# A change to a kernel

A Trainium2 kernel in raw Bass. Each change is traced through the code before it is run; then its result is given, and at the end why.

## The inputs

From the reference program:

~~~python
D_MODEL = 1024
BATCH = 1
SEQ = 512
DEPTH = 2
BRANCH_W = D_MODEL // 2
N_BRANCHES = 3
POOL_WINDOWS = (2, 4, 8, 16)
POOL_GROUPS = 4
POOL_GROUP_W = BRANCH_W // POOL_GROUPS
RET_HEADS = 4
RET_HEAD_DIM = BRANCH_W // RET_HEADS
RET_CHUNK = 128
ROPE_BASE = 10000.0
RWKV_HEAD_DIM = 64
RWKV_HEADS = BRANCH_W // RWKV_HEAD_DIM
RWKV_W_LORA = 64
RWKV_A_LORA = 64
RWKV_SHIFT_W = 3 * BRANCH_W + RWKV_W_LORA + RWKV_A_LORA
IN_SPLIT_SIZES = (BRANCH_W, BRANCH_W, BRANCH_W, BRANCH_W, BRANCH_W, BRANCH_W,
                  RWKV_SHIFT_W, BRANCH_W, N_BRANCHES * D_MODEL)
D_IN = sum(IN_SPLIT_SIZES)
NORM_EPS = 1e-6
RET_NORM_EPS = 1e-5
RWKV_NORM_EPS = 64e-5
DEPTH_2 = 1
HEAD_DIM = 64
N_HEADS_DIL = 8
N_HEADS_FOX = 8
D_DIL = N_HEADS_DIL * HEAD_DIM
D_FOX = N_HEADS_FOX * HEAD_DIM
D_MIX = D_DIL + D_FOX
D_IN_2 = 3 * D_DIL + 3 * D_FOX + N_HEADS_FOX
DILATED_BRANCHES = ((128, 1), (512, 4), (2048, 16))
SEG = 128
BLOCK_Q = 128
N_BUCKETS = 32
MAX_DISTANCE = 2048
def setup_inputs(seed=0):
    out = dict(first_inputs(seed))
    for name, value in second_inputs(seed + 1).items():
        if name != "x":
            out[name + "_2"] = value
    return out
def setup_inputs(seed=0):
    import zlib
    import numpy as np
    out = dict(_drawn_inputs(seed))
    spreads = {}
    factors = {'ret_norm_g': 3.015,
     'rwkv_w2': 4.266,
     'rwkv_a0': 3.454,
     'rwkv_ln_w': 3.297,
     'rwkv_ln_b': 8.0,
     'out_norm_dil_2': 3.667,
     'out_norm_fox_2': 2.961,
     'ffn_norm_2': 3.028,
     'b_router_group_2': 4.818,
     'b_router_expert_2': 8.0,
     'final_norm_2': 2.722}
    for name, (base, spread) in spreads.items():
        noise = np.random.default_rng([zlib.crc32(name.encode()), seed]).standard_normal(out[name].shape)
        drawn = base * np.exp(spread * noise) if base else spread * noise
        out[name] = __import__('jax').numpy.asarray(drawn.astype(out[name].dtype))
    for name, factor in factors.items():
        out[name] = (out[name] * factor).astype(out[name].dtype)
    return out
~~~

## The kernel

This version passes the check below. Parts that the changes do not touch are left out, as marked.

~~~python
import math
from contextlib import ExitStack
import numpy as np
import concourse.bass as bass
from concourse import mybir
F32 = mybir.dt.float32
FR = mybir.dt.float32r
I32 = mybir.dt.int32
ALU = mybir.AluOpType
ACT = mybir.ActivationFunctionType
AX_X = mybir.AxisListType.X
P = 128
T = 512
NT = T // P
D = 1024
KD = D // P
W = 512
CW = W // P
LAYERS = 2
RET_H, RET_D = 4, 128
RW_H, RW_D = 8, 64
WINDOWS = (2, 4, 8, 16)
RMS_EPS = 1e-6
# ... lines 24 to 27 left out
SUB = 32
# ... lines 29 to 32 left out
HD = 64
ATT_SCALE = HD ** -0.5
# ... lines 35 to 48 left out
FIRST, LAYER_B = {}, 0
# ... lines 50 to 80 left out
def constants():
# ... lines 82 to 94 left out
    scale = RET_D ** -0.5
# ... lines 96 to 123 left out
def program(nc, ada, wstream, lparams, gparams, consts, distances, experts, last_norm, x_in, pos_in, out):
    with ExitStack() as ctx:
# ... lines 126 to 131 left out
        def r(a):
            return bass.AP(tensor=one_pass[a.tensor.name], offset=a.offset, ap=a.ap)
        SEM, PER, given = {}, {}, {}
# ... lines 135 to 141 left out
        wmem = sb("wmem", [P, 2 * RING, CHUNK], split=True)
        xT = sb("xT", [P, KD, T], split=True)
        hT = sb("hT", [P, KD, T], split=True)
        h_hi = sb("h_hi", [P, KD, T], split=True)
# ... lines 146 to 149 left out
        br_pool = sb("br_pool", [P, CW, T], split=True)
# ... lines 151 to 153 left out
        w_sb, u_sb = wu_sb[:, 0:T], wu_sb[:, T:2 * T]
# ... lines 155 to 165 left out
        hvar = sb("hvar", [P, 32])
# ... lines 167 to 179 left out
        banks = ctx.enter_context(nc.psum_tensor("banks", [P, 8, T], F32))
# ... lines 181 to 183 left out
        def glob(name, c=None):
            a, b = GCOL[name]
            return gpar[:, a:b] if c is None else gpar[:, a + c:a + c + 1]
        def con(name, c=None):
            a, b = CCOL[name]
            return cst[:, a:b] if c is None else cst[:, a + c:a + c + 1]
        ident = con("ident")
        SL = [slots[:, i] for i in range(9)]
# ... lines 192 to 212 left out
        k_tail, o_tok, br_ret, o_sq = X1, V_, X2, G_
# ... lines 214 to 221 left out
        jobs = []
        def job(name, drained, k):
            jobs.append((name, drained, k))
# ... lines 225 to 246 left out
        for i, what in enumerate("vbk"):
# ... lines 248 to 272 left out
        for i, what in enumerate("qkv"):
# ... lines 274 to 307 left out
        JOB = {name: j for j, (name, _, _) in enumerate(jobs)}
        full_of = lambda name: ("bank_full", JOB[name] + 1)
# ... lines 310 to 356 left out
        def landed(engine, b, base=0):
# ... lines 358 to 367 left out
        FIRST_STEPS = KD + 1
# ... lines 369 to 419 left out
        def setup_scalar(act):
            act.wait_ge(SEM["glob_loaded"], 16)
            nc.scalar.activation(c_act[:, :], glob("c"), ACT.Silu).then_inc(SEM["c_ready"], 1)
            act.wait_ge(SEM["x_loaded"], 16)
            for k in range(KD):
                nc.scalar.activation(hT[:, k, :], xT[:, k, :], ACT.Square).then_inc(SEM["first_sq"], 1)
            act.wait_ge(SEM["const_loaded"], 16)
            act.wait_ge(SEM["first_sum"], 1)
            nc.scalar.activation(rstd[:, :], banks[:, 1], ACT.Sqrt, bias=con("eps")).then_inc(SEM["first_root"], 1)
# ... lines 429 to 438 left out
        def setup_vector(dve):
# ... lines 440 to 466 left out
            for i, b in enumerate(BY_DVE):
                if i == 3:
                    dve.wait_ge(SEM["first_root"], 1)
                    v.reciprocal(rstd[:, :], rstd[:, :]).then_inc(SEM["first_rstd"], 1)
                dve.wait_ge(SEM[f"ada_loaded{b}"], 16)
                at = FIRST_STEPS * i
                for k in range(KD):
# ... lines 474 to 476 left out
                    else:
                        dve.wait_ge(SEM["first_step"], at + k - 1)
                        ins = v.scalar_tensor_tensor(acc, w_k, c_k, acc, ALU.mult, ALU.add)
                    ins.then_inc(SEM["first_step"], 1)
                dve.wait_ge(SEM["first_step"], at + KD)
# ... lines 482 to 485 left out
            v.tensor_tensor(mods[:, 8:24], banks[:, 0, 0:16], glob("b_first"), ALU.add).then_inc(SEM["first_mods"], 1)
            dve.wait_ge(SEM["first_mods"], 1)
            v.scalar_tensor_tensor(mods[:, 24:32], mods[:, 16:24], 1.0, glob("norm_first"), ALU.add, ALU.mult).then_inc(SEM["first_mods"], 1)
        def layer_sync(sp, L):
            def after(name, k):
                sp.wait_ge(SEM[name], L * PER[name] + k)
# ... lines 492 to 527 left out
            at = FIRST["merge"] + 6
            for cp in range(1, KD // 2):
                for j in range(ADA_PER):
# ... lines 531 to 533 left out
                    at = to
# ... lines 535 to 539 left out
        def layer_tensor(pe, L):
            state_ = {"job": 0}
            def after(name, k=None):
                pe.wait_ge(SEM[name], L * PER[name] + (PER[name] if k is None else k))
            def open_bank(name):
                j = state_["job"]
                assert jobs[j][0] == name, (name, jobs[j])
                if j >= 8 or L > 0:
                    drained, k = jobs[j - 8][1:]
                    after(drained, k if j >= 8 else k - PER[drained])
                state_["job"] = j + 1
                return banks[:, (L * NJ + j) % 8]
            def full(mm):
                inc(mm, "bank_full")
            def weights(b):
                after("w_split", split_count(b))
                return [w.rearrange("p (k n) -> p k n", k=KD) for w in chunk(b)]
            def whole(b):
                return landed(pe, b, L * PER[f"wload{b % RING}"])
            def feature_job(name, b):
                w, o = weights(b), open_bank(name)
                for k in range(KD):
                    for i, (lhs, rhs) in enumerate(products(w, (h_hi, hT))):
                        mm = nc.tensor.matmul(o, r(lhs[:, k, :]), r(rhs[:, k, :]),
                                              start=(k == 0 and i == 0), stop=(k == KD - 1 and i == 2))
                full(mm)
# ... lines 566 to 568 left out
            def project_tok(prefix, parts=range(2)):
                for b in parts:
                    o = [open_bank(f"{prefix}{b}{tp}") for tp in range(2)]
                    for half in range(2):
                        at = FIRST[prefix] + 2 * b + half
# ... lines 574 to 635 left out
            for n in range(NT):
                o = [open_bank(f"dg{n}{e}") for e in range(2)]
                for c in range(CW):
                    for e in range(2):
                        half = slice(64 * e, 64 * e + 64)
# ... lines 641 to 796 left out
            for cp in range(KD // 2):
                first = FIRST["merge"] + 9 * cp
# ... lines 799 to 835 left out
        def layer_scalar(act, L):
            def after(name, k=None):
                act.wait_ge(SEM[name], L * PER[name] + (PER[name] if k is None else k))
            def bank(name):
                after("bank_full", JOB[name] + 1)
                return banks[:, (L * NJ + JOB[name]) % 8]
            shift = mods_mem[:, L % 2, 8:16]
            def high(b, l=L):
                if b >= LAYER_B:
                    b, l = b - LAYER_B, L + 1
                if l == LAYERS:
                    w = landed(act, b, 16 * LAYERS * LAYER_B // RING)
                    nc.scalar.activation(r(chunk(b)[0]), w, ACT.Copy).then_inc(SEM["a_high"], 1)
# ... lines 849 to 898 left out
            for n in range(NT):
                o = [bank(f"dg{n}{e}") for e in range(2)]
                j = (L * NJ + JOB[f"dg{n}0"]) % 8
                for k in range(SUBS):
                    rows = slice(k * SUB, k * SUB + SUB)
# ... lines 904 to 937 left out
            def ret_copies(z, what, b):
                at = FIRST[f"ret{what}"] + 2 * b
# ... lines 940 to 963 left out
            for cp in range(KD // 2):
                first = FIRST["merge"] + 9 * cp
# ... lines 966 to 995 left out
        def layer_vector(dve, L):
            v = nc.vector
            def after(name, k=None):
                dve.wait_ge(SEM[name], L * PER[name] + (PER[name] if k is None else k))
            def bank(name):
                after("bank_full", JOB[name] + 1)
                return banks[:, (L * NJ + JOB[name]) % 8]
            done = {}
            def step(ins, name):
                inc(ins, name)
                done[name] = done.get(name, 0) + 1
                after(name, done[name])
# ... lines 1008 to 1083 left out
            for i in range(SUB - 1):
                rows, rest = i + 1, SUB - 1 - i
# ... lines 1086 to 1220 left out
            def modulation_sums(cp):
                at = 8 * (cp - 1)
                step(v.tensor_tensor(mods[:, at:at + 8], bank(f"ada{cp}")[:, 0:8], stage[:, at:at + 8], ALU.add), "mods_step")
            for cp in range(KD // 2):
# ... lines 1225 to 1231 left out
                for cc in range(2):
                    c = 2 * cp + cc
                    for n in range(3):
# ... lines 1235 to 1237 left out
                        part = (mT[:, c, :], w_sb[:, :], u_sb[:, :])[n]
# ... lines 1239 to 1257 left out
        def layer_gpsimd(pool, L):
            g = nc.gpsimd
            def after(name, k):
                pool.wait_ge(SEM[name], L * PER[name] + k)
# ... lines 1262 to 1268 left out
            def step(ins):
                inc(ins, "pool_step")
                count[0] += 1
                after("pool_step", count[0])
# ... lines 1273 to 1298 left out
            for n in range(NT):
# ... lines 1300 to 1303 left out
                for k in range(SUBS):
                    rows = slice(k * SUB, k * SUB + SUB)
# ... lines 1306 to 1310 left out
            if L == LAYERS - 1:
                for b in range(RING):
                    pool.wait_ge(SEM["a_high"], b + 1)
                    hi, lo = chunk(b)
                    g.tensor_tensor(r(lo), lo, r(hi), ALU.subtract).then_inc(SEM["a_split"], 1)
# ... lines 1316 to 1341 left out
        assert numbers == list(range(numbers[0], numbers[-1] + 1))
        nc.sync.sem_clear(range(numbers[0], numbers[-1] + 1))
        nc.all_engine_barrier()
        layer_ctx.close()
# ... lines 1346 to 1367 stand in the diff
            for n in range(NT):
                for i in range(2):
                    job(f"{what}{n}{i}", done, n + 1)
        RB = 6
        JOB = {name: j for j, (name, _, _) in enumerate(jobs)}
        DRAIN = {name: (sem_name, k) for name, sem_name, k in jobs}
        att_jobs = list(jobs)
        full_of = lambda name: ("att_full", JOB[name] + 1)
        chunk_used = []
        for kind in range(2):
            chunk_used += [full_of(f"{w}{c}") for w in (("qd", "kd"), ("qf", "kf"))[kind] for c in range(CW)]
            for b in range(2):
                chunk_used += [("half_read", 2 * kind + b + 1), full_of(f"v{'df'[kind]}{2 * b + 1}")]
        chunk_used += [full_of(f"ao{c}") for c in range(KD)]
        assert len(chunk_used) == ATT_B
# ... lines 1383 to 1389 stand in the diff
            sem(name)
        qd, kd, vd, qf, kf, vf = SL[:6]
        o_tok = [SL[6], SL[7]]
        bias_d = [SL[8][:, h, :] for h in range(4)] + [br_pool[:, h, :] for h in range(4)]
        bias_pair = [m[:, h:h + 2, :] for m in (SL[8], br_pool) for h in (0, 2)]
        neg_c = gm_mem[:, :].rearrange("p (h t) -> p h t", h=FOX_H)
        w_f = state[:, 0, :].rearrange("p (i n) -> p i n", i=2)
        w_fk = [w_f[:, i].rearrange("p (k h) -> p k h", k=KD) for i in range(2)]
        att_stat = cosT[:, :, :].rearrange("p a b -> p (a b)")[:, 0:4 * DIL_H * NT].rearrange("p (s i) -> p s i", s=2)
        squares_mem = slots[:, 6:8].rearrange("p s c t -> p (s c) t")
# ... lines 1400 to 1406 stand in the diff
        x_rows = h_hi[:, :, :].rearrange("p k t -> p (k t)").rearrange("p (n d) -> p n d", n=NT)
        n_max, n_sum = att_stat[:, 0, :], att_stat[:, 1, :]
        rstd_tok = hsum[:, 0:NT]
        PAIRS = TOP_K * NT
        flat_pool = br_pool[:, :, :].rearrange("p c t -> p (c t)")
        taken = [0]
        def cut(*dims):
            at, n = taken[0], math.prod(dims)
            taken[0] = at + n
# ... lines 1416 to 1433 left out
        BLK_W = KD // 2 * 2 * FF
# ... lines 1435 to 1448 left out
        def load_block(sp, j):
            kind, e = stream[j]
            at = "abd".index(kind) * BLK_W
            sp.dma_start(raw[j % NRAW], experts[e, :, at:at + BLK_W]).then_inc(SEM[f"raw_loaded{j % NRAW}"], 16)
        rows = hT[:, :, :].rearrange("p k t -> p (k t)")
# ... lines 1454 to 1485 left out
        def further(engine, body, last=None):
# ... lines 1487 to 1507 left out
        with nc.Block() as block:
            @block.sync
            def _(sp):
# ... lines 1511 to 1514 left out
                sp.dma_start(dil_rows.rearrange("h (p y) -> h p y", y=DIL_ROW),
                             dil_once.unsqueeze(1).broadcast_to([DIL_H, P, DIL_ROW])).then_inc(SEM["dr_spread"], 16)
                for b in range(RING, OUT + RING):
# ... lines 1518 to 1523 left out
                    if b == CW + DIL_H + 1:
# ... lines 1525 to 1527 left out
                        sp.dma_start(gm_mem[:, :], negc_once.rearrange("h t -> (h t)").unsqueeze(0).broadcast_to([P, FOX_H * T])) \
                          .then_inc(SEM["negc_loaded"], 16)
                for b in range(OUT + RING, ATT_B):
                    load_chunk(b)
                sp.wait_ge(SEM["pv_step"], len(pairs))
                for j in range(EARLY):
                    load_block(sp, j)
                sp.wait_ge(SEM["att_full"], JOB[f"ot{KD - 1}"] + 1)
                for j in range(EARLY, LATER):
                    load_block(sp, j)
                for n in range(NT):
                    sp.wait_ge(SEM["h_tok"], n + 1)
                    sp.dma_start(h_rows_dram[n * P:n * P + P], h_rows[:, n, :]).then_inc(SEM["h_stored"], 16)
                sp.wait_ge(SEM["att_full"], len(att_jobs))
                sp.dma_start(fnorm, last_norm).then_inc(SEM["fnorm_loaded"], 16)
# ... lines 1543 to 1564 left out
            def _(pe):
                at = [0]
                def after(name, k):
                    pe.wait_ge(SEM[name], k)
                def open_bank(name):
                    j = at[0]
                    assert att_jobs[j][0] == name, (name, att_jobs[j])
                    if j >= RB:
                        after(*att_jobs[j - RB][1:])
                    at[0] = j + 1
                    return banks[:, j % RB]
                def full(mm):
                    mm.then_inc(SEM["att_full"], 1)
# ... lines 1578 to 1592 stand in the diff
                    mm = nc.tensor.matmul(o, con("mean"), squares_mem[:, k, :], start=(k == 0), stop=(k == KD - 1))
                full(mm)
                after("f_split", 1)
                o = [open_bank("f")[0:FOX_H, :], open_bank("qd0")]
                w = [w_fk, [part.rearrange("p (k n) -> p k n", k=KD) for part in weights(0)]]
# ... lines 1598 to 1609 left out
                for i, what in enumerate(("qd", "kd", "vd", "qf", "kf", "vf")):
# ... lines 1611 to 1614 left out
                    for b in range(2):
                        o = [open_bank(f"{what}{2 * b + tp}") for tp in range(2)]
                        for half in range(2):
                            w = [part.rearrange("p (k n) -> p k n", k=KD // 2) for part in weights(CW * i + 2 * b + half)]
                            for n in range(NT):
                                cols = slice(n % 2 * 256, n % 2 * 256 + 256)
                                for k in range(KD // 2):
                                    for j, (lhs, rhs) in enumerate(products((h_hi, hT), w)):
                                        mm = nc.tensor.matmul(o[n // 2][:, cols], r(lhs[:, KD // 2 * half + k, n * P:n * P + P]),
                                                              r(rhs[:, k, :]), start=(half == 0 and n % 2 == 0 and k == 0 and j == 0),
                                                              stop=(half == 1 and k == KD // 2 - 1 and j == 2), skip_group_check=True)
                                if half == 1 and n % 2 == 1:
# ... lines 1627 to 1658 stand in the diff
                    v = (vd, vf)[kind]
                    after("pt_ready", i + 1)
                    group = 4 * kind + tb
                    if h == 0 and group >= 2:
                        after("o_step", 2 * (group - 1))
                    o = banks[:, 6 + group % 2]
                    for e in range(2):
                        cols = slice((h + e) * HD, (h + e) * HD + HD)
                        for sb_ in range(tb + 1):
# ... lines 1668 to 1687 stand in the diff
                    for n in range(NT):
# ... lines 1689 to 1695 stand in the diff
                logit_part(KD - 1)
                after("sq_summed", KD - 1)
                for n in range(NT):
                    mm = nc.tensor.matmul(banks[:, COUNT_BANK, n:n + 1], squares_2[0][:, n * P:n * P + P], con("mean")[:, 0:1],
                                          start=True, stop=True)
                mm.then_inc(SEM["sums_ready"], 1)
                def rows_of(name, z, tiles):
                    for n in tiles:
                        for i in range(2):
                            o = open_bank(f"{name}{n}{i}")
# ... lines 1706 to 1721 left out
                def turn(e):
                    after(f"xs_loaded{e % NXS}", 16 * (e // NXS) + 16)
                    if e == 0:
                        after("x_tok", NT)
                    if e == 1:
                        after("x_high", 1)
                    if e > 1:
                        after("x_low", e - 1)
                    turn_rows(xs[e % NXS], 0, banks[:, 0])
                    turn_rows(xs[e % NXS], 1, banks[:, 1]).then_inc(SEM["turned"], 1)
# ... lines 1732 to 1797 left out
                    down(heT[0], w_dn, 1, banks[:, 5]).then_inc(SEM["e_down"], 1)
                further(pe, body)
            @block.scalar
            def _(act):
                def after(name, k):
                    act.wait_ge(SEM[name], k)
                def bank(name):
                    act.wait_ge(SEM["att_full"], JOB[name] + 1)
                    return banks[:, JOB[name] % RB]
                def mean_root():
                    for k in range(KD):
                        after("n_out", k + 1)
                        nc.scalar.activation(squares_mem[:, k, :], xT[:, k, :], ACT.Square).then_inc(SEM["n_sq"], 1)
                    nc.scalar.activation(rstd[:, :], bank("ss1"), ACT.Sqrt, bias=con("eps")).then_inc(SEM["n_root"], 1)
                def high(b):
# ... lines 1813 to 1818 stand in the diff
                    after("n_out", KD + k + 1)
                    nc.scalar.activation(r(h_hi[:, k, :]), hT[:, k, :], ACT.Copy).then_inc(SEM["hn_high"], 1)
                after("f_step", 2)
                nc.scalar.activation(f_tmp, f_tmp, ACT.Exp).then_inc(SEM["f_act"], 1)
                after("f_act", 1)
                nc.scalar.activation(f_tmp, f_tmp, ACT.Ln, bias=1.0).then_inc(SEM["f_act"], 1)
                for i, (z, what) in enumerate(((qd, "qd"), (kd, "kd"), (vd, "vd"), (qf, "qf"), (kf, "kf"), (vf, "vf"))):
# ... lines 1826 to 1831 stand in the diff
                            o = o.rearrange("p (n f) -> p n f", n=2)
                            dst = z[:, 2 * (c % 2):2 * (c % 2) + 2, (c // 2) * 256:(c // 2) * 256 + 256]
                        nc.scalar.activation(dst, o, ACT.Copy).then_inc(SEM["qkv_ready"], 1)
                        if what[0] != "v" or c % 2 == 1:
                            high(CW * i + c + RING)
                def token_squares(group):
# ... lines 1838 to 1845 stand in the diff
                    m = (pairs[i][1] + 1) * P
                    bank(f"p{i}1")
# ... lines 1848 to 1877 stand in the diff
                    nc.scalar.activation(h_gain[:, c, :], xT[:, c, :], ACT.Copy, scale=glob("ffn_norm", c)).then_inc(SEM["h_gained"], 1)
                    high(OUT + c + RING)
                after("sums_ready", 1)
                nc.scalar.activation(rstd_tok, banks[:, COUNT_BANK, 0:NT], ACT.Sqrt, bias=con("eps")).then_inc(SEM["t_root"], 1)
                def two_banks(name, n):
                    bank(f"{name}{n}1")
                    j = JOB[f"{name}{n}0"] % RB
                    return banks[:, j:j + 2, :]
                def x_out(n):
                    nc.scalar.activation(x_rows[:, n, :].rearrange("p (i t) -> p i t", i=2), two_banks("xk", n), ACT.Copy).then_inc(SEM["x_tok"], 1)
                after("t_rstd", 1)
                for n in range(NT):
                    nc.scalar.activation(h_rows[:, n, :].rearrange("p (i t) -> p i t", i=2), two_banks("hk", n), ACT.Copy,
                                         scale=rstd_tok[:, n:n + 1]).then_inc(SEM["h_tok"], 1)
                def expert_high(g):
# ... lines 1893 to 1899 left out
                    for i in range(2):
                        cols = slice(i * CHUNK, i * CHUNK + CHUNK)
                        nc.scalar.activation(r(raw_hi[g % NHI][:, cols]), raw[j % NRAW][:, cols], ACT.Copy).then_inc(SEM["eh_ready"], 1)
                def turned_high(e):
# ... lines 1904 to 1907 left out
                    nc.scalar.activation(r(dst) if e > 0 else dst, banks[:, 0:2, 0:4 * SLOT], ACT.Copy).then_inc(SEM["x_high"], 1)
                def hidden_out(e):
# ... lines 1910 to 1912 left out
                    nc.scalar.activation(heT[e % 2], banks[:, 4, 0:HE], ACT.Copy).then_inc(SEM["he_out"], 1)
                def first_half_out(e):
# ... lines 1915 to 1917 left out
                    nc.scalar.activation(ys[e % NYS][:, halves[0]], banks[0:SLOT, DOWN_BANK + 2 * e % DOWN_BANKS], ACT.Copy).then_inc(SEM["y_act"], 1)
# ... lines 1919 to 1925 left out
                nc.scalar.activation(g_gap, g_gap, ACT.Exp).then_inc(SEM["route_exp"], 1)
                after("route_step", ODDS_STEP)
                nc.scalar.activation(odds, odds, ACT.Exp).then_inc(SEM["route_exp"], 1)
# ... lines 1929 to 1949 left out
                def body(i):
                    if i > 0:
                        act.wait_ge(SEM["e_stored"], 16 * i)
                    nc.scalar.activation(col_more, tab_T[0:SLOT, i + EXPERTS:i + EXPERTS + 1], ACT.Copy).then_inc(SEM["e_col"], 1)
# ... lines 1954 to 1959 left out
                    nc.scalar.activation(ys[0].rearrange("p (i w) -> p i w", i=2), banks[0:SLOT, 4:6], ACT.Copy).then_inc(SEM["e_y"], 1)
                further(act, body)
                for n in range(NT):
                    act.wait_ge(SEM["z_added"], TOP_K * (n + 1))
                    nc.scalar.activation(back[n][0], x_rows[:, n, :], ACT.Square, accum_out=z_var[:, n:n + 1]).then_inc(SEM["z_sq"], 1)
                    act.wait_ge(SEM["z_sq"], n + 1)
                    nc.scalar.activation(z_var[:, n:n + 1], z_var[:, n:n + 1], ACT.Sqrt, scale=1.0 / D, bias=con("eps")).then_inc(SEM["z_root"], 1)
            @block.vector
            def _(dve):
                v = nc.vector
                count = {}
                def after(name, k):
                    dve.wait_ge(SEM[name], k)
                def bank(name):
                    dve.wait_ge(SEM["att_full"], JOB[name] + 1)
                    return banks[:, JOB[name] % RB]
                def step(ins, name):
                    ins.then_inc(SEM[name], 1)
                    count[name] = count.get(name, 0) + 1
                    after(name, count[name])
                def scale(out_, gain):
                    for k in range(KD):
                        v.scalar_tensor_tensor(out_[:, k, :], xT[:, k, :], glob(gain, k), rstd[:, :], ALU.mult, ALU.mult) \
                            .then_inc(SEM["n_out"], 1)
                def norm(out_, gain):
                    after("n_root", 1)
                    step(v.reciprocal(rstd[:, :], rstd[:, :]), "n_mean")
                    scale(out_, gain)
# ... lines 1988 to 1993 stand in the diff
                    after("s_exp", DIL_H * (group + 1))
                    inv = n_sum[:, DIL_H * group:DIL_H * (group + 1)]
                    step(v.reciprocal(inv, inv), "o_step")
                    o = banks[:, 6 + group % 2].rearrange("p (h d) -> p h d", h=DIL_H)
                    step(v.tensor_tensor(o_tok[kind][:, tb, :].rearrange("p (h d) -> p h d", h=DIL_H), o,
                                         inv.unsqueeze(2).broadcast_to([P, DIL_H, HD]), ALU.mult), "o_step")
                scale(xT, "final_g")
                norm(hT, "attn_norm")
                for k in range(KD):
                    after("hn_high", k + 1)
                    v.tensor_tensor(r(hT[:, k, :]), hT[:, k, :], r(h_hi[:, k, :]), ALU.subtract).then_inc(SEM["hn_split"], 1)
# ... lines 2005 to 2009 left out
                for n in range(NT):
                    first = 0.0 if n == 0 else f_sb[:, n * P - 1:n * P]
                    step(v.tensor_tensor_scan(f_sb[:, n * P:n * P + P], con("ones")[0:FOX_H, :], f_tmp[:, n * P:n * P + P],
                                              first, ALU.mult, ALU.add), "negc_step")
                after("bias_loaded", 16 * DIL_H)
                for i, (kind, tb, h) in enumerate(pairs):
                    n = (tb + 1) * P
                    if kind:
                        after("negc_loaded", 16)
                        bias = neg_c[:, h:h + 2, 0:n]
                    else:
                        bias = bias_pair[h // 2][:, :, T - n:T]
                    if i >= 4:
# ... lines 2023 to 2042 stand in the diff
                        add_square(c - 1)
                add_square(KD - 1)
                after("t_root", 1)
                v.reciprocal(rstd_tok, rstd_tok).then_inc(SEM["t_rstd"], 1)
                after("t_rstd", 1)
                route_op = lambda ins: step(ins, "route_step")
                def beside(ins):
                    ins.then_inc(SEM["route_step"], 1)
                    count["route_step"] = count.get("route_step", 0) + 1
# ... lines 2052 to 2106 left out
                v.tensor_tensor(tile_id, tile_id, con("ids").unsqueeze(2).broadcast_to([P, PAIRS, TILES]), ALU.mult).then_inc(SEM["places_ready"], 1)
# ... lines 2108 to 2111 left out
                v.scalar_tensor_tensor(t_idx[0:SLOT, :], tab, NOWHERE, tab_T[0:SLOT, :], ALU.add, ALU.subtract).then_inc(SEM["idx_set"], 1)
# ... lines 2113 to 2121 left out
                def lower(g):
# ... lines 2123 to 2125 left out
                    for i in range(2):
# ... lines 2127 to 2129 left out
                        v.tensor_tensor(r(lo), lo, r(raw_hi[g % NHI][:, cols]), ALU.subtract).then_inc(SEM["el_ready"], 1)
                def turned_low(e):
                    after("x_high", e + 1)
                    w = lambda a: a.rearrange("p (i w) -> p i w", i=2)
                    v.tensor_tensor(r(w(x_lo[e % 2])), banks[:, 0:2, 0:4 * SLOT], r(w(x_hi[e % 2])), ALU.subtract).then_inc(SEM["x_low"], 1)
# ... lines 2135 to 2162 left out
                def body(i):
# ... lines 2164 to 2167 left out
                    v.tensor_tensor(t_more, col_more, tok_more, ALU.subtract).then_inc(SEM["e_idx"], 1)
# ... lines 2169 to 2179 left out
                def normed(n):
                    dve.wait_ge(SEM["z_root"], n + 1)
                    v.reciprocal(z_var[:, n:n + 1], z_var[:, n:n + 1]).then_inc(SEM["z_rstd"], 1)
# ... lines 2183 to 2195 left out
            def _(pool):
                def low(first, end):
                    for b in range(first, end):
                        pool.wait_ge(SEM["a_high"], b + 1)
                        hi, lo = chunk(b)
                        nc.gpsimd.tensor_tensor(r(lo), lo, r(hi), ALU.subtract).then_inc(SEM["a_split"], 1)
                pool.wait_ge(SEM["f_high"], 1)
                nc.gpsimd.tensor_tensor(r(w_f[:, 1]), glob("w_f"), r(w_f[:, 0]), ALU.subtract).then_inc(SEM["f_split"], 1)
# ... lines 2204 to 2236 left out
def pack(i):
# ... lines 2238 to 2248 left out
    for l in range(LAYERS):
# ... lines 2250 to 2252 left out
        part = lambda name: w_in[:, o[name]:o[name] + 512]
# ... lines 2254 to 2264 left out
        for cp in range(KD // 2):
# ... lines 2266 to 2268 left out
            pairs = [(n, c) for c in (2 * cp, 2 * cp + 1) for n in range(3)]
# ... lines 2270 to 2316 left out
~~~

## The check

Each version is built for the chip and then run in the instruction-level simulator with its race detector on. The run must end, and the outputs must be finite and agree with the reference within bounds. A version can fail by a data race, a semaphore race, a deadlock, NaN or inf, wrong values, a read of memory that it has not written, or a refusal by the build. The simulator fills memory that was never written with NaN and refuses most reads of bytes that still belong to an earlier tile.

## Change 1, to the kernel above

~~~diff
--- before.py
+++ after.py
@@ -1346,22 +1346,31 @@
         jobs = []
         job("ss1", "n_root", 1)
         job("f", "f_step", 1)
+        pairs = [(kind, tb, h) for kind in range(2) for tb in range(NT) for h in range(0, DIL_H, 2)]
+        PER_GRP = DIL_H // 2
+        AHEAD = 2
+        FIRST_TURNS = {6 * PER_GRP - 1: (0, 1), 6 * PER_GRP + 1: (2, 3)}
         for i, what in enumerate(("qd", "kd", "vd", "qf", "kf", "vf")):
             for c in range(CW):
+                if what == "vf" and c == 2:
+                    assert len(jobs) % 2 == 0
+                    for k in range(AHEAD):
+                        for e in range(2):
+                            job(f"s{k}{e}", "s_shifted", k + 1)
                 job(f"{what}{c}", "qkv_ready", 4 * i + c + 1)
-        pairs = [(kind, tb, h) for kind in range(2) for tb in range(NT) for h in range(0, DIL_H, 2)]
-        PER_GRP = DIL_H // 2
-        assert len(jobs) % 2 == 0
-        for i in range(-2, len(pairs)):
+        for i in range(len(pairs)):
             for e in range(2):
-                if i + 2 < len(pairs):
-                    job(f"s{i + 2}{e}", "s_shifted", i + 3)
+                if i + AHEAD < len(pairs):
+                    job(f"s{i + AHEAD}{e}", "s_shifted", i + AHEAD + 1)
             for e in range(2):
-                if i >= 0:
-                    job(f"p{i}{e}", "pt_ready", i + 1)
-        for c in range(KD):
-            job(f"ot{c}", "oT_ready", c + 1)
-        for c in range(KD):
+                job(f"p{i}{e}", "pt_ready", i + 1)
+            for c in FIRST_TURNS.get(i, ()):
+                job(f"ot{c}", "oT_split", c + 1)
+        for c in range(2):
+            job(f"ao{c}", "x_att", c + 1)
+        for c in range(CW, KD):
+            job(f"ot{c}", "oT_split", c + 1)
+        for c in range(2, KD):
             job(f"ao{c}", "x_att", c + 1)
         assert len(jobs) % 2 == 0
         for what, done in (("hk", "h_tok"), ("xk", "x_tok")):
@@ -1383,7 +1392,7 @@
         OUT = 6 * CW
         for name in ("att_full", "bias_loaded", "h_stored", "fnorm_loaded",
                      "n_sq", "sq_summed", "n_mean", "n_root", "n_out", "f_step", "f_act", "negc_step", "qkv_ready", "negc_stored", "negc_loaded",
-                     "s_shifted", "s_max", "s_exp", "pt_ready", "pv_step", "o_step", "o_sq", "o_root", "o_scaled",
+                     "s_shifted", "s_max", "s_exp", "pt_ready", "pv_step", "o_step", "o_sq", "o_root", "o_rstd", "o_scaled",
                      "oT_ready", "x_att", "h_gained", "sums_ready", "t_root", "t_rstd", "route_step", "route_exp", "chosen_ready", "rank_ready",
                      "places_ready", "tab_ready", "tile_ready", "tiles_ready", "idx_set", "h_tok", "x_tok", "half_read",
                      "f_high", "f_split", "hn_high", "hn_split", "oT_split"):
@@ -1400,7 +1409,9 @@
         s_buf = [hT[:, 2 * i:2 * i + 2, :] for i in range(4)]
         p_buf = [flat_ztp[:, 2 * i * T:2 * i * T + 2 * T].rearrange("p (e t) -> p e t", e=2) for i in range(3)]
         f_sb, f_tmp = w_sb[0:FOX_H, :], u_sb[0:FOX_H, :]
-        oT = hT
+        s_first = [SL[7][:, i, :].rearrange("p (e t) -> p e t", e=2) for i in range(AHEAD)]
+        s_tile = lambda i: s_first[i] if i < AHEAD else s_buf[i % 4]
+        o_low = [br_pool[:, c, :] for c in range(CW)] + [hT[:, c, :] for c in range(CW, KD)]
         squares_2 = [flat_ztp[:, k * T:k * T + T] for k in range(6)] + [w_sb[:, :], u_sb[:, :]]
         h_gain = gm_mem[:, :].rearrange("p (k t) -> p k t", k=KD)
         h_rows = hT[:, :, :].rearrange("p k t -> p (k t)").rearrange("p (n d) -> p n d", n=NT)
@@ -1578,15 +1589,31 @@
                 def weights(b):
                     after("a_split", b + 1)
                     return chunk(b)
-                def feature_job(name, b, x, fresh=False):
+                def feature_job(name, b, x):
                     w, o = [part.rearrange("p (k n) -> p k n", k=KD) for part in weights(b)], open_bank(name)
                     for k in range(KD):
-                        if fresh:
-                            after("oT_split", k + 1)
                         for i, (lhs, rhs) in enumerate(products(w, x)):
                             mm = nc.tensor.matmul(o, r(lhs[:, k, :]), r(rhs[:, k, :]),
                                                   start=(k == 0 and i == 0), stop=(k == KD - 1 and i == 2))
                     full(mm)
+                def scores(i):
+                    kind, tb, h = pairs[i]
+                    q, k = ((qd, kd), (qf, kf))[kind]
+                    c, n = h // 2, (tb + 1) * P
+                    o = [open_bank(f"s{i}{e}") for e in range(2)]
+                    half = [slice(64 * e, 64 * e + 64) for e in range(2)]
+                    query, keys = [q[rows, c, tb * P:n] for rows in half], [k[rows, c, :] for rows in half]
+                    if kind == 0:
+                        for e in range(2):
+                            full(nc.tensor.matmul(o[e][:, 0:n], query[e], keys[e][:, 0:n], start=True, stop=True))
+                    else:
+                        if tb > 0:
+                            for e in range(2):
+                                nc.tensor.matmul(o[e][:, 0:tb * P], query[e], keys[e][:, 0:tb * P], start=True, stop=True)
+                        for e in range(2):
+                            nc.tensor.matmul(o[e][:, tb * P:n], query[e], keys[e][:, tb * P:n], start=True, stop=False)
+                        for e in range(2):
+                            full(nc.tensor.matmul(o[e][:, tb * P:n], ident, con("causal"), start=False, stop=True))
                 o = open_bank("ss1")
                 for k in range(KD):
                     after("n_sq", k + 1)
@@ -1627,32 +1654,18 @@
                                     full(mm)
                             if half == 0:
                                 mm.then_inc(SEM["half_read"], 1)
-                after("qkv_ready", 24)
-                def scores(i):
-                    kind, tb, h = pairs[i]
-                    q, k = ((qd, kd), (qf, kf))[kind]
-                    c, n = h // 2, (tb + 1) * P
-                    o = [open_bank(f"s{i}{e}") for e in range(2)]
-                    half = [slice(64 * e, 64 * e + 64) for e in range(2)]
-                    query, keys = [q[rows, c, tb * P:n] for rows in half], [k[rows, c, :] for rows in half]
-                    if kind == 0:
-                        for e in range(2):
-                            full(nc.tensor.matmul(o[e][:, 0:n], query[e], keys[e][:, 0:n], start=True, stop=True))
-                    else:
-                        if tb > 0:
-                            for e in range(2):
-                                nc.tensor.matmul(o[e][:, 0:tb * P], query[e], keys[e][:, 0:tb * P], start=True, stop=True)
-                        for e in range(2):
-                            nc.tensor.matmul(o[e][:, tb * P:n], query[e], keys[e][:, tb * P:n], start=True, stop=False)
-                        for e in range(2):
-                            full(nc.tensor.matmul(o[e][:, tb * P:n], ident, con("causal"), start=False, stop=True))
+                        if what == "vf" and b == 0:
+                            after("qkv_ready", 8)
+                            for k in range(AHEAD):
+                                scores(k)
+                after("qkv_ready", 12)
                 def turn(i):
                     kind, tb, h = pairs[i]
                     for e in range(2):
                         after("s_exp", 2 * i + e + 1)
                         o = open_bank(f"p{i}{e}")
                         for sb_ in range(tb + 1):
-                            mm = nc.tensor.transpose(o[:, sb_ * P:sb_ * P + P], s_buf[i % 4][:, e, sb_ * P:sb_ * P + P], ident)
+                            mm = nc.tensor.transpose(o[:, sb_ * P:sb_ * P + P], s_tile(i)[:, e, sb_ * P:sb_ * P + P], ident)
                         full(mm)
                 def values(i):
                     kind, tb, h = pairs[i]
@@ -1668,20 +1681,37 @@
                             mm = nc.tensor.matmul(o[:, cols], p_buf[i % 3][:, e, sb_ * P:sb_ * P + P],
                                                   v[:, sb_, cols], start=(sb_ == 0), stop=(sb_ == tb))
                     mm.then_inc(SEM["pv_step"], 1)
-                for i in range(-2, len(pairs) + 1):
-                    if i + 2 < len(pairs):
-                        scores(i + 2)
-                    if 0 <= i < len(pairs):
-                        turn(i)
-                    if i >= 1:
-                        values(i - 1)
-                for c in range(KD):
+                def turn_out(c):
                     after("o_scaled", 4 * (c // CW) + 4)
                     o = open_bank(f"ot{c}")
                     for n in range(NT):
                         f0 = (c % CW) * P
                         mm = nc.tensor.transpose(o[:, n * P:n * P + P], o_tok[c // CW][:, n, f0:f0 + P], ident)
                     full(mm)
+                def out_part(w, o, kind):
+                    for k in range(kind * CW, kind * CW + CW):
+                        after("oT_split", CW if kind == 0 else k + 1)
+                        for i, (lhs, rhs) in enumerate(((w[0], h_hi[:, k, :]), (w[0], o_low[k]), (w[1], h_hi[:, k, :]))):
+                            mm = nc.tensor.matmul(o, r(lhs[:, k, :]), r(rhs), start=(k == 0 and i == 0), stop=(k == KD - 1 and i == 2))
+                    return mm
+                def out_weights(c):
+                    return [part.rearrange("p (k n) -> p k n", k=KD) for part in weights(OUT + c)]
+                for i in range(len(pairs) + 1):
+                    if i + AHEAD < len(pairs):
+                        if pairs[i + AHEAD][0] == 1:
+                            after("qkv_ready", 24)
+                        scores(i + AHEAD)
+                    if i < len(pairs):
+                        turn(i)
+                    if i >= 1:
+                        values(i - 1)
+                    for c in FIRST_TURNS.get(i, ()):
+                        turn_out(c)
+                o = [open_bank(f"ao{c}") for c in range(2)]
+                for c in range(2):
+                    out_part(out_weights(c), o[c], 0)
+                for c in range(CW, KD):
+                    turn_out(c)
                 w_r = glob("w_route").rearrange("p (k e) -> p k e", k=KD)
                 def logit_part(c):
                     after("h_gained", c + 1)
@@ -1689,7 +1719,10 @@
                         nc.tensor.matmul(banks[:, LOGIT_BANK, n * ROUTE:(n + 1) * ROUTE], h_gain[:, c, n * P:n * P + P], w_r[:, c, :],
                                          start=(c == 0 and n == 0), stop=(c == KD - 1), skip_group_check=True)
                 for c in range(KD):
-                    feature_job(f"ao{c}", OUT + c, (h_hi, oT), fresh=(c == 0))
+                    if c >= 2:
+                        o = open_bank(f"ao{c}")
+                        out_part(out_weights(c), o, 0)
+                    full(out_part(out_weights(c), o if c >= 2 else o[c], 1))
                     if c >= 2:
                         logit_part(c - 2)
                 logit_part(KD - 2)
@@ -1813,6 +1846,13 @@
                     if b < ATT_B:
                         w = landed(act, b, 16 * LAYERS * LAYER_B // RING)
                         nc.scalar.activation(r(chunk(b)[0]), w, ACT.Copy).then_inc(SEM["a_high"], 1)
+                def exps(i):
+                    n = (pairs[i][1] + 1) * P
+                    after("s_max", i + 1)
+                    for e in range(2):
+                        at = 2 * i + e
+                        nc.scalar.activation(s_tile(i)[:, e, 0:n], s_tile(i)[:, e, 0:n], ACT.Exp, bias=n_max[:, at:at + 1],
+                                             accum_out=n_sum[:, at:at + 1]).then_inc(SEM["s_exp"], 1)
                 nc.scalar.activation(r(w_f[:, 0]), glob("w_f"), ACT.Copy).then_inc(SEM["f_high"], 1)
                 mean_root()
                 for k in range(KD):
@@ -1826,6 +1866,9 @@
                     for c in range(CW):
                         if what[0] == "v" and c % 2 == 0:
                             high(CW * i + c + RING)
+                        if what == "vf" and c == 2:
+                            for k in range(AHEAD):
+                                exps(k)
                         o = bank(f"{what}{c}")
                         dst = z[:, c, :]
                         if what[0] == "v":
@@ -1838,8 +1881,15 @@
                     after("o_step", 2 * group + 2)
                     if group:
                         after("o_sq", group)
-                    nc.scalar.activation(u_sb[:, :], o_tok[group // NT][:, group % NT, :], ACT.Square,
+                    nc.scalar.activation(u_sb[:, :], o_tok[group // NT][:, group % NT, :], ACT.Square, scale=(DIL_H * HD) ** -0.5,
                                          accum_out=hvar[:, group:group + 1]).then_inc(SEM["o_sq"], 1)
+                def token_scale(group):
+                    z = o_tok[group // NT][:, group % NT, :]
+                    nc.scalar.activation(z, z, ACT.Copy, scale=hvar[:, group:group + 1]).then_inc(SEM["o_scaled"], 1)
+                def tile_roots(first, end):
+                    nc.scalar.activation(hvar[:, first:end], hvar[:, first:end], ACT.Sqrt, bias=con("eps")).then_inc(SEM["o_root"], 1)
+                def out_high(c):
+                    nc.scalar.activation(r(h_hi[:, c, :]), bank(f"ot{c}"), ACT.Copy, scale=glob("out_norm", c)).then_inc(SEM["oT_ready"], 1)
                 def turned(i):
                     if i >= 3:
                         after("pv_step", i - 2)
@@ -1848,30 +1898,34 @@
                     j = JOB[f"p{i}0"] % RB
                     nc.scalar.activation(p_buf[i % 3][:, :, 0:m], banks[:, j:j + 2, 0:m], ACT.Copy).then_inc(SEM["pt_ready"], 1)
                 for i, (kind, tb, h) in enumerate(pairs):
-                    n = (tb + 1) * P
-                    after("s_max", i + 1)
-                    for e in range(2):
-                        at = 2 * i + e
-                        nc.scalar.activation(s_buf[i % 4][:, e, 0:n], s_buf[i % 4][:, e, 0:n], ACT.Exp, bias=n_max[:, at:at + 1],
-                                             accum_out=n_sum[:, at:at + 1]).then_inc(SEM["s_exp"], 1)
+                    if i >= AHEAD:
+                        exps(i)
                     if i >= 1:
                         turned(i - 1)
                     if h == 4 and i > PER_GRP:
                         token_squares(i // PER_GRP - 1)
+                    if i == 4 * PER_GRP + 2:
+                        after("o_sq", NT)
+                        tile_roots(0, NT)
+                    if i in (5 * PER_GRP, 5 * PER_GRP + 1):
+                        after("o_rstd", 1)
+                        for tb in (0, 1) if i == 5 * PER_GRP else (2, 3):
+                            token_scale(tb)
+                    for c in FIRST_TURNS.get(i - 1, ()):
+                        out_high(c)
                 turned(len(pairs) - 1)
+                after("o_sq", 2 * NT - 1)
+                tile_roots(NT, 2 * NT - 1)
                 token_squares(2 * NT - 1)
-                after("o_step", 17)
-                nc.scalar.activation(hvar[:, 0:8], hvar[:, 0:8], ACT.Sqrt).then_inc(SEM["o_root"], 1)
-                after("o_step", 18)
-                for kind in range(2):
-                    for tb in range(NT):
-                        j = 4 * kind + tb
-                        nc.scalar.activation(o_tok[kind][:, tb, :], o_tok[kind][:, tb, :], ACT.Copy, scale=hvar[:, j:j + 1]) \
-                            .then_inc(SEM["o_scaled"], 1)
-                for c in range(KD):
-                    o = bank(f"ot{c}")
-                    nc.scalar.activation(r(h_hi[:, c, :]), o, ACT.Copy, scale=glob("out_norm", c))
-                    nc.scalar.activation(oT[:, c, :], o, ACT.Copy, scale=glob("out_norm", c)).then_inc(SEM["oT_ready"], 1)
+                after("o_sq", 2 * NT)
+                tile_roots(2 * NT - 1, 2 * NT)
+                after("o_rstd", 2)
+                for group in range(NT, 2 * NT - 1):
+                    token_scale(group)
+                after("o_rstd", 3)
+                token_scale(2 * NT - 1)
+                for c in range(CW, KD):
+                    out_high(c)
                 for c in range(KD):
                     after("x_att", c + 1)
                     nc.scalar.activation(squares_2[c], xT[:, c, :], ACT.Square).then_inc(SEM["n_sq"], 1)
@@ -1988,6 +2042,13 @@
                 def add_square(k):
                     after("n_sq", KD + k + 1)
                     step(v.tensor_tensor(squares_2[0], squares_2[0], squares_2[k], ALU.add), "sq_summed")
+                def tile_rstd(first, end, k):
+                    after("o_root", k)
+                    v.reciprocal(hvar[:, first:end], hvar[:, first:end]).then_inc(SEM["o_rstd"], 1)
+                def out_low(c):
+                    after("oT_ready", c + 1)
+                    v.scalar_tensor_tensor(r(o_low[c]), bank(f"ot{c}"), glob("out_norm", c), r(h_hi[:, c, :]), ALU.mult, ALU.subtract) \
+                        .then_inc(SEM["oT_split"], 1)
                 def gather(group):
                     kind, tb = group // NT, group % NT
                     after("pv_step", PER_GRP * (group + 1))
@@ -2023,20 +2084,21 @@
                         after("att_full", JOB[f"p{i - 4}1"] + 1)
                     bank(f"s{i}1")
                     j = JOB[f"s{i}0"] % RB
-                    step(v.scalar_tensor_tensor(s_buf[i % 4][:, :, 0:n], banks[:, j:j + 2, 0:n], ATT_SCALE, bias,
+                    step(v.scalar_tensor_tensor(s_tile(i)[:, :, 0:n], banks[:, j:j + 2, 0:n], ATT_SCALE, bias,
                                                 ALU.mult, ALU.add), "s_shifted")
-                    v.tensor_reduce(n_max[:, 2 * i:2 * i + 2], s_buf[i % 4][:, :, 0:n], AX_X, ALU.max, negate=True) \
+                    v.tensor_reduce(n_max[:, 2 * i:2 * i + 2], s_tile(i)[:, :, 0:n], AX_X, ALU.max, negate=True) \
                         .then_inc(SEM["s_max"], 1)
                     if h == 2 and i > PER_GRP:
                         gather(i // PER_GRP - 1)
+                    if i == 5 * PER_GRP:
+                        tile_rstd(0, NT, 1)
+                    for c in FIRST_TURNS.get(i - 2, ()):
+                        out_low(c)
                 gather(2 * NT - 1)
-                after("o_sq", 8)
-                step(v.tensor_scalar(hvar[:, 0:8], hvar[:, 0:8], 1.0 / (DIL_H * HD), RMS_EPS, ALU.mult, ALU.add), "o_step")
-                after("o_root", 1)
-                step(v.reciprocal(hvar[:, 0:8], hvar[:, 0:8]), "o_step")
-                for c in range(KD):
-                    after("oT_ready", c + 1)
-                    v.tensor_tensor(r(oT[:, c, :]), oT[:, c, :], r(h_hi[:, c, :]), ALU.subtract).then_inc(SEM["oT_split"], 1)
+                tile_rstd(NT, 2 * NT - 1, 2)
+                tile_rstd(2 * NT - 1, 2 * NT, 3)
+                for c in range(CW, KD):
+                    out_low(c)
                 for c in range(KD):
                     v.tensor_tensor(xT[:, c, :], bank(f"ao{c}"), xT[:, c, :], ALU.add).then_inc(SEM["x_att"], 1)
                     if c >= 2:
~~~

### Trace

**Step 1, inventory.**
- Job list: `s0*`, `s1*` move between `vf1` and `vf2`. `ot0..3` sit after `p23*` and `p25*` and drain on `oT_split`. The tail is `ao0, ao1, ot4..7, ao2..7`.
- Semaphores: `o_rstd` is added.
- Buffers: `s_first` lies in `SL[7]`, and `o_low` in `br_pool` and `hT[:, 4:8]`.
- PE: `scores` moves up, and `turn_out`, `out_part` and `out_weights` are new. The `qkv_ready` waits become 8, 12 and 24. `ao0` and `ao1` are opened early and finished late.
- ACT: `exps`, `token_scale`, `tile_roots` and `out_high`. `hvar` is handled in columns 0:4, 4:7 and 7:8.
- DVE: `tile_rstd` and `out_low`. The two late `o_step` operations go.

**Step 2, job numbers.** `ss1` and `f` are 0 and 1, `qd..kf` are 2 to 21, and `vf0`, `vf1` are 22 and 23. The assert sees 24, which is even. `s00..s11` are 24 to 27, and `vf2`, `vf3` are 28 and 29. For i up to 23, `s(i+2)` is 30+4i and `p(i)` is 32+4i. So `p23*` is 124 and 125, `ot0`, `ot1` are 126 and 127, `s26*` is 128, `p25*` is 134, `ot2`, `ot3` are 136 and 137, `s28*` is 138 and `p31*` is 156 and 157. The tail gives `ao0` 158, `ao1` 159, `ot4..ot7` 160 to 163 and `ao2..7` 164 to 169. Every two-bank read starts at an even number, so `banks[:, j:j+2]` stays within six banks.

**Step 3, early scores.** Does `scores(0)` have its operands and banks? `after("qkv_ready", 8)` covers `qd` and `kd`. Job 24 waits for job 18, `qkv_ready` 17, and job 27 waits for 20. ACT reaches those before `vf`. At c == 2 ACT runs `high(22 + RING)`, whose chunk is released by `half_read` 4. PE gives that after `scores(0)` and `scores(1)`, and its `vf2` bank needs `qkv_ready` 21, already copied. Then `exps` waits for `s_max` 1, which needs DVE and the bias loads. The bias load lines are left out, but no printed wait makes them depend on `vf2`.

**Step 4, `s_first`.** `SL[7][:, i, :]` holds 512 floats, viewed as 2 by 256. Pairs 0 and 1 have tb = 0, so n = 128 fits. The bytes were last used as `squares_mem`, read by the `ss1` matmuls. DVE waits for `s01` on `att_full`, later in PE order, and the Trainium skill states that matmuls complete in program order. `s_tile(2)` is `hT[:, 4:6]`, and its bank wait lies after the last `vf` matmul, so those reads of `hT` are over.

**Step 5, scaling of group 0..3.** `token_squares(3)` runs at i = 18, needing `o_step` 8 from `gather(3)` at DVE i = 17. `tile_roots(0, 4)` follows behind `after("o_sq", NT)`. DVE at i = 20 has already raised `s_max` 21 before it waits for `o_root` 1. ACT at i = 20 waits for `o_rstd` 1, which depends only on ACT i = 18. The Square scale 512^-0.5 yields the mean, and Sqrt adds `con("eps")`, whose printed uses are the other RMS roots. `o_scaled` reaches 4 at i = 21, before PE's turn at i = 23.

**Step 6, first turns.** `s27*` (132, 133) waits for jobs 126 and 127, so `oT_split` 1 and 2. DVE delivers them at i = 25 after `gather(5)`, which needs `pv_step` 24 from PE i = 24. PE at i = 24 needs `s_shifted` 26, raised before that gather, and `pt_ready` 24 from ACT i = 24. ACT then does `out_high(0)` and `out_high(1)`, whose transposes were issued at PE i = 23. No circle there. For `ot2`, `ot3`, job 142 (`s29`) waits for `oT_split` 3 from DVE i = 27, which waits for ACT i = 26; that finishes on `s_max` 27 and `ot3`. Also clear.

**Step 7, `out_low` operands.** `scalar_tensor_tensor` has one PSUM input and one SBUF tensor input, which is legal by the Trainium skill's PSUM page. The ACT read of the bank precedes the DVE read through `oT_ready`, and PE reuses it after `oT_split`. `br_pool` bias was last read by DVE at i = 15, on the same engine and long finished by i = 25, since every pass contains a `step` wait. Whether left-out GpSimd lines write `br_pool` cannot be judged.

**Step 8, the counter `att_full` in the tail.** `bank(name)` waits for `JOB[name] + 1`, so it presumes that jobs fill in list order. Do they still? After `p31*`, 158 jobs (0 to 157) have each called `full` once, so the count is 158. PE then runs `o = [open_bank(f"ao{c}") for c in range(2)]` and `out_part(out_weights(c), o[c], 0)`; neither calls `full`. `turn_out(4..7)` follows, each with `full(mm)`: the count goes to 159, 160, 161 and 162. Only then does `full(out_part(out_weights(c), o if c >= 2 else o[c], 1))` raise it for `ao0`.

ACT's `out_high(4)` waits for 161, met when `ot6` fills. `out_high(5)` waits for 162, met when `ot7` fills. `out_high(6)` waits for 163, and the count is 162. The 163rd increment belongs to `ao0`.

**Step 9, can `ao0` fill?** Its second half runs k = 4..7 behind `after("oT_split", CW if kind == 0 else k + 1)`. k = 4 wants 5 and k = 5 wants 6; DVE gives both from `oT_ready` 5 and 6, since its own `bank` waits 161 and 162 are met. k = 6 wants 7, which is `out_low(6)`, which waits for `oT_ready` 7, which is `out_high(6)`, which waits for `att_full` 163, which is `ao0`. That is a circle among PE, ACT and DVE. No other printed instruction increments `att_full`, and every one of PE's earlier jobs is already counted. SyncE's wait for `JOB["ot7"] + 1` = 164 could not be met either.

**Step 10, the rest.** The late `hvar` columns are ordered by `o_sq` 7 and 8, `o_root` 2 and 3, and `o_rstd` 2 and 3. `ao2` (164) waits for `x_att` 1, which would follow once `ao0` filled. `logit_part` uses its bank only after `h_gained`, hence after the last gather.

**Step 11, weighing.** The early-score and first-turn parts close on printed waits. The early waits of `out_high(4)` and `out_high(5)` ask for more than they need, so they read nothing unfinished. The stall of steps 8 and 9 depends on no timing and is met on every schedule. The forecast is that the run stops with PE held at `oT_split` 7, ACT at `att_full` 163 and DVE at `oT_ready` 7.

Verdict before the run: it deadlocks (chance of passing: 3 in 100).

### Result

The version failed with a data race.

~~~text
RaceCondition: Single-core race (core 0)
READ(wmem_r_49) without proper synchronization with prior op WRITE(wmem) that updates wload0 to 1088, but this READ only waited on wload0 >= 1072. The prior op is SDMA packets on HWDGE queue of SP (qSPDynamicHW) engines 0,1,2,3,4,5,6,7,8,9,10,11,12,13,14,15 (#283 on engine 0).
Prior Instruction I-11575 :  SP DMACopy wait:S[att_full]>=159 out=[dt.float32@wmem_set:[[6144, 128], [1, 1024]]] in=[dt.float32@wstream_set+26345472:[[1024, 128], [1, 1024]]] queue=qSPDynamicHW mode=Copy oob_is_err=True cce_op=AluOpType.bypass single_packet=False ant_dge_precooked=True  update:S[wload0]+=16
Current Instruction I-13739 :  PE Matmult out=[dt.float32@banks_set+1024:[[4096, 128], [1, 512]]] in=[dt.float32r@h_hi_r_52_set+2048:[[4096, 128], [1, 512]], dt.float32r@wmem_r_49_set+512:[[6144, 128], [1, 128]]] start_tensor_calc=False stop_tensor_calc=False tile_size=(128, 128) tile_position=(0, 0) 
~~~

## Trying a fix

Step 8 found the fault: fills leave list order. `chunk_used` frees the `ao0` chunk at `att_full` 159, which `ot4` supplies, so SP reloads it (`wload0` to 1088). PE's `ao0` at k = 4 (bank 2, `h_hi` +2048) still reads the chunk. The repair must number late jobs by fill.

~~~diff
--- before.py
+++ after.py
@@ -1367,9 +1367,7 @@
             for c in FIRST_TURNS.get(i, ()):
                 job(f"ot{c}", "oT_split", c + 1)
-        for c in range(2):
-            job(f"ao{c}", "x_att", c + 1)
         for c in range(CW, KD):
             job(f"ot{c}", "oT_split", c + 1)
-        for c in range(2, KD):
+        for c in range(KD):
             job(f"ao{c}", "x_att", c + 1)
         assert len(jobs) % 2 == 0
@@ -1682,7 +1680,6 @@
                                                   v[:, sb_, cols], start=(sb_ == 0), stop=(sb_ == tb))
                     mm.then_inc(SEM["pv_step"], 1)
-                def turn_out(c):
+                def turn_out(c, o):
                     after("o_scaled", 4 * (c // CW) + 4)
-                    o = open_bank(f"ot{c}")
                     for n in range(NT):
                         f0 = (c % CW) * P
@@ -1707,10 +1704,11 @@
                         values(i - 1)
                     for c in FIRST_TURNS.get(i, ()):
-                        turn_out(c)
+                        turn_out(c, open_bank(f"ot{c}"))
+                o_late = [open_bank(f"ot{c}") for c in range(CW, KD)]
                 o = [open_bank(f"ao{c}") for c in range(2)]
                 for c in range(2):
                     out_part(out_weights(c), o[c], 0)
                 for c in range(CW, KD):
-                    turn_out(c)
+                    turn_out(c, o_late[c - CW])
                 w_r = glob("w_route").rearrange("p (k e) -> p k e", k=KD)
                 def logit_part(c):
~~~

Now `ot4..7` are jobs 158 to 161 and `ao0`, `ao1` are 162 and 163, the order of their fills, so every `att_full` wait means its own job. PE opens all six banks first; their drains end at `pt_ready` 32, which `values(31)` already awaited. `ao2` waits for `oT_split` 5 and `ao6` for `x_att` 1, without a circle. What remains is a hidden fault, such as a left-out writer of `br_pool` meeting `o_low`; a pass is likely. Chance of passing: 82 in 100.

The patched version passed the check.

The pass confirms that fills out of list order were the fault; no chip ran the patched version. The patch cures it: the `ao0` chunk is freed at 163, raised by `ao0`'s last matmul. The early first halves and first turns stay. `ao6` and `ao7` now wait for `x_att` 1 and 2 before opening, where they waited for `oT_split`. The printed code shows no other place to mend, and no hunk was tested alone.

## Why change 1 failed

The deciding rule is the code's own: `JOB[name] + 1` names a fill only where banks fill in list order. Before the change each late job was opened and filled before the next was opened, so that held. The body of `load_chunk` is left out, but the message shows its wait at 159, which is the `ao0` entry of `chunk_used`. A chip would be harmed too: nothing orders the DMA write after the later reads of `ao0`, so `ao0` can take another chunk's weights.

The trace in hindsight. Step 8 found the root but followed it only into ACT's waits. Step 11 stated that the early waits "ask for more than they need, so they read nothing unfinished". That is true of `out_high(4)` and `out_high(5)`. The shifted count also makes the waits for `ao0` and `ao1` ask for too little: 159 and 160 against real fills at 163 and 164. Step 3 used a `half_read` entry of `chunk_used`, but no step visited its `ao` entries. Step 11 then ranked the circle of step 9 first without asking what happens before PE reaches k = 6.

The circle follows from the printed waits but was not run to its end, since the race came first. The patched version does not have it: `ot6` is job 160, so `bank("ot6")` waits for 161, and SP's wait for `ot7` is 162.

Step 4 also left out that `SL[7]` is `o_tok[1]`; `gather(4)` writes it only long after pairs 0 and 1 are turned.

To carry over. When a change lets a job fill after jobs listed behind it, recompute every wait derived from its list position. Waits of the overtaken job become too weak and can free its input buffers or release its output early, while those of the overtaking jobs become too strong and can deadlock.
